# A change to a kernel

A Trainium2 kernel in raw Bass. Each change is traced through the code before it is run; then its result is given, and at the end why.

## The inputs

From the reference program:

~~~python
D_MODEL = 1024
BATCH = 1
SEQ = 128
DEPTH = 1
DEC_BATCH = 1
DEC_SEQ = 1024
PAST_LEN = 128
F32 = jnp.float32
GRID_W = 64
EPS = 1e-6
NEG = -1e30
M_HEADS = 4
M_WIDTH = D_MODEL // 2
M_DH = M_WIDTH // M_HEADS
M_CHUNK = 64
A_HEADS = 8
A_KV = 2
A_REP = A_HEADS // A_KV
A_DH = (D_MODEL // 2) // A_HEADS
WINDOW = 128
BLOCK = 128
ROPE_BASE = 10000.0
IN_SIZES = (M_WIDTH, M_WIDTH, M_WIDTH, M_WIDTH, 4 * M_HEADS, A_HEADS * A_DH, A_KV * A_DH, A_KV * A_DH)
IN_COLS = 4 * M_WIDTH + 4 * M_HEADS + (A_HEADS + 2 * A_KV) * A_DH
N_KEYS = 128
N_EXPERTS = N_KEYS * N_KEYS
P_HEADS = 8
P_DKEY = 256
P_HALF = P_DKEY // 2
P_TOPK = 16
P_TOKBLK = 128
kernel_name = 'hybrid_mlstm_swa_peer_diffusion_step'
_drawn_inputs = setup_inputs
def setup_inputs(seed: int = 0) -> dict:
    key = jax.random.key(seed)
    ks = jax.random.split(key, 28)
    def nrm(k, shape, s=1.0):
        return (s * jax.random.normal(k, shape)).astype(F32)
    gate_base = jnp.tile(jnp.repeat(jnp.array([0.0, 3.0], F32), M_HEADS), 2)
    return {
        'x_prompt': nrm(ks[0], (BATCH, SEQ, D_MODEL)),
        'x_sample': nrm(ks[1], (DEC_BATCH, DEC_SEQ, D_MODEL)),
        'c': nrm(ks[2], (DEC_BATCH, D_MODEL)),
        'cache_attn_k': nrm(ks[3], (DEC_BATCH, DEPTH, PAST_LEN, A_KV, A_DH)),
        'cache_attn_v': nrm(ks[4], (DEC_BATCH, DEPTH, PAST_LEN, A_KV, A_DH)),
        'state_mlstm_C': nrm(ks[5], (DEC_BATCH, DEPTH, 2, M_HEADS, M_DH, M_DH)),
        'state_mlstm_n': nrm(ks[6], (DEC_BATCH, DEPTH, 2, M_HEADS, M_DH)),
        'state_mlstm_m': nrm(ks[7], (DEC_BATCH, DEPTH, 2, M_HEADS)),
        'c_ctx': nrm(ks[8], (D_MODEL,)),
        'w_ada': nrm(ks[9], (DEPTH, D_MODEL, 6 * D_MODEL), D_MODEL ** -0.5),
        'b_ada': nrm(ks[10], (DEPTH, 6 * D_MODEL), 0.01),
        'norm1_g': 1.0 + nrm(ks[11], (DEPTH, D_MODEL), 0.05),
        'norm2_g': 1.0 + nrm(ks[12], (DEPTH, D_MODEL), 0.05),
        'w_in': nrm(ks[13], (DEPTH, D_MODEL, IN_COLS), D_MODEL ** -0.5),
        'b_gates': gate_base + nrm(ks[14], (DEPTH, 4 * M_HEADS), 0.5),
        'mh_norm_g': 1.0 + nrm(ks[15], (DEPTH, M_WIDTH), 0.05),
        'q_norm_g': 1.0 + nrm(ks[16], (DEPTH, A_DH), 0.05),
        'k_norm_g': 1.0 + nrm(ks[17], (DEPTH, A_DH), 0.05),
        'sink_logits': nrm(ks[18], (DEPTH, A_HEADS)),
        'w_out': nrm(ks[19], (DEPTH, D_MODEL, D_MODEL), D_MODEL ** -0.5),
        'peer_w_q': nrm(ks[20], (DEPTH, D_MODEL, P_HEADS * P_DKEY), D_MODEL ** -0.5),
        'peer_sub_a': nrm(ks[21], (DEPTH, N_KEYS, P_HALF), P_HALF ** -0.5),
        'peer_sub_b': nrm(ks[22], (DEPTH, N_KEYS, P_HALF), P_HALF ** -0.5),
        'peer_u': nrm(ks[23], (DEPTH, N_EXPERTS, D_MODEL), D_MODEL ** -0.5),
        'peer_v': nrm(ks[24], (DEPTH, N_EXPERTS, D_MODEL), P_HEADS ** -0.5),
    }
def setup_inputs(seed=0):
    import zlib
    import numpy as np
    out = dict(_drawn_inputs(seed))
    spreads = {}
    factors = {'state_mlstm_C': 5.638,
     'state_mlstm_n': 8.0,
     'state_mlstm_m': 8.0,
     'mh_norm_g': 3.198,
     'q_norm_g': 7.988,
     'sink_logits': 44.354}
    for name, (base, spread) in spreads.items():
        noise = np.random.default_rng([zlib.crc32(name.encode()), seed]).standard_normal(out[name].shape)
        drawn = base * np.exp(spread * noise) if base else spread * noise
        out[name] = __import__('jax').numpy.asarray(drawn.astype(out[name].dtype))
    for name, factor in factors.items():
        out[name] = (out[name] * factor).astype(out[name].dtype)
    return out
~~~

## The kernel

This version passes the check below. Parts that the changes do not touch are left out, as marked.

~~~python
from contextlib import ExitStack
from itertools import chain
import numpy as np
import concourse.bass as bass
from concourse import mybir
ALU = mybir.AluOpType
ACT = mybir.ActivationFunctionType
AX = mybir.AxisListType
F32 = mybir.dt.float32
U32 = mybir.dt.uint32
P = 128
D = 1024
KD = D // P
TILES = 9
COND = 2
MH, MW = 4, 512
AH, AKV, ADH = 8, 2, 64
# ... lines 18 to 24 stand in the diff
C_Q, C_K, C_V, C_O, C_A, C_R = (i * 512 for i in range(6))
REST = IN_COLS - C_R
EPS = 1e-6
NEG = -1e30
C1 = P + 1
NC = 2
TOKS = P // NC
ADA_LOADS = 2 * 16
SPAN = SLOTS // NC
class Names:
    pass
class Count:
    def __init__(self, eng, sem, per=0, t=0, tick=None):
        self.eng, self.sem, self.base, self.k, self.tick = eng, sem, t * per, 0, tick
    def link(self, ins):
        self.k += 1
        ins.then_inc(self.sem, 1)
        self.eng.wait_ge(self.sem, self.base + self.k)
        if self.tick is not None:
# ... lines 44 to 46 left out
CELL = MW + MH * C1
# ... lines 48 to 55 left out
def conditioning(nc, g, io):
# ... lines 57 to 59 left out
    with ExitStack() as ctx:
        def sb(name, shape, dt=F32):
            return ctx.enter_context(nc.sbuf_tensor(name, shape, dt))
        def sem(name):
            return ctx.enter_context(nc.semaphore(name))
# ... lines 65 to 81 left out
        with nc.Block() as block:
# ... lines 83 to 119 left out
            def _(pe):
# ... lines 121 to 137 left out
                for i, dst in enumerate((shiftT, scaleT)):
# ... lines 139 to 182 left out
def gate_rows(dve, g, t, c, both=None):
# ... lines 184 to 199 left out
    if both is None:
        dve.tensor_copy(g.mprev[0:32, bass.ds(t + 1, 1)], g.mx[0:32, end])
    dve.tensor_scalar(g.rows[0][96:96 + MH, cols], g.rows[0][0:MH, cols], g.cum[0:MH, end], None, ALU.add)
    if both is not None:
# ... lines 204 to 212 left out
def cell_kv(g, x):
    g.kk.append(x[:, 0:MW].rearrange("p (h n) -> p h n", h=MH))
    g.v1.append(x[:, MW:CELL].rearrange("p (h n) -> p h n", h=MH))
def cell_buffers(g, ssb):
# ... lines 217 to 221 left out
    g.num2 = ssb("ml_num", [P, 2, MH, C1])
    g.den = [ssb(f"ml_den{d}", [P, MH]) for d in range(2)]
    g.cs2 = ssb("ml_c", [P, 2, MH, C1])
# ... lines 225 to 228 left out
    g.kk, g.v1 = [], []
# ... lines 230 to 254 left out
def weighted_keys(pool, g, i, d):
    return pool.tensor_tensor(g.kk[i], g.kk[i], g.cols[d][:, 3, :].unsqueeze(2).to_broadcast([P, MH, P]), ALU.mult)
# ... lines 257 to 281 left out
def project_in(nc, g, io):
# ... lines 283 to 286 left out
    with ExitStack() as ctx:
        def sb(name, shape, dt=F32):
            return ctx.enter_context(nc.sbuf_tensor(name, shape, dt))
        def sem(name):
            return ctx.enter_context(nc.semaphore(name))
# ... lines 292 to 356 left out
        with nc.Block() as block:
# ... lines 358 to 433 left out
            def _(pool):
                pool.memset(gates[:], 0.0).then_inc(s_gz, 1)
                pool.memset(g.ends[:], 0.0).then_inc(s_gz, 1)
                pool.memset(kv_v[:, :, P:C1], 1.0).then_inc(s_gz, 1)
# ... lines 438 to 462 left out
            def _(pe):
# ... lines 464 to 474 left out
                def tile(t, par, first=False, last=False):
# ... lines 476 to 478 left out
                    for b, (c0, n) in enumerate(((C_A, 512), (C_R, REST), (C_Q, 512), (C_K, 512), (C_V, 512), (C_O, 512))):
# ... lines 480 to 482 left out
                        if b >= 3 or not first:
                            if b < 2:
                                pe.wait_ge(s_za, t * 4 - 2 + b)
                            elif b == 2:
                                pe.wait_ge(s_za, t * 4)
                            elif b < 5:
# ... lines 489 to 542 left out
            def _(act):
# ... lines 544 to 552 left out
                def tile(t, par, first=False, last=False):
# ... lines 554 to 572 left out
                    elif not first:
# ... lines 574 to 616 left out
            def _(dve):
# ... lines 618 to 718 left out
                        dve.scalar_tensor_tensor(ada_acc[cnd], ada_w[m % AW], g.silu[:, k, cnd:cnd + 1],
                                                 ada_b if k == 0 else ada_acc[cnd], ALU.mult, ALU.add).then_inc(s_a, 1)
                def ada_take(n):
                    dve.wait_ge(s_at, n + 1)
                    cols = akTp[:, 3 * P:3 * P + KD * COND].rearrange("p (k c) -> p k c", c=COND)
                    if PARTS[n] == 3:
                        dve.tensor_copy(g.shift[:, 1], cols).then_inc(s_ae, 1)
                    elif PARTS[n] == 4:
                        ca.link(dve.tensor_scalar(g.scale[:, 1], cols, 1.0, None, ALU.add))
                        dve.tensor_tensor(g.scale[:, 1], g.scale[:, 1],
                                          g.norms[:, 1].unsqueeze(2).to_broadcast([P, KD, COND]), ALU.mult).then_inc(s_ae, 1)
                    else:
                        for half in range(2):
                            for cnd in range(COND):
                                ins = dve.tensor_copy(junk[32 * cnd:32 * cnd + 1, half * 512:(half + 1) * 512],
                                                      xTp[half][32 * cnd:32 * cnd + 1, :])
                        ins.then_inc(s_ae, 1)
# ... lines 736 to 742 stand in the diff
    UNITS = 2 * TILES
    ML = 3 * UNITS
    LEAD = 6
    FIRST = 3
    NG = NSIDE // 4
    TURN = 6
    ROWS = TURN + 11
    PART = TURN + 28
    LEAD_STEPS = TURN + 24
    HQ = NSIDE // 2
# ... lines 753 to 758 stand in the diff
    def tiles(t):
        return (t, 0 if t == 0 else TILES - t)
    def second(t):
        return TURN + 14 if t else LEAD_STEPS - 11
    def parts(t):
        return ((0, 2), (2, 2), (4, 4)) if t == 0 else ((0, 4), (4, 4))
    def routed(t, i):
        return i + 1 + (t * 2 + 1 if t else 0)
    def pieces(heads):
        return 9 + 2 * heads
    def picks(t, i):
        if i == 0:
            return TURN + 11
        after = picks(t, i - 1) + pieces(parts(t)[i - 1][1])
        return max(after, second(t) + 11) if parts(t)[i][0] == PH // 2 else after
    def steps_ahead(t):
        return PART if t else LEAD_STEPS
    def steps_of(t):
        return picks(t, len(parts(t)) - 1) + pieces(PH // 2)
    def query_at(t, k):
        for half, at in enumerate((TURN, second(t))):
            if at <= k < at + 11:
                return half, k - at
        return None, 0
    def due(t, r):
        if t == STREAMED - 1:
            return r < WQ_AT
        return t == 0 and r < SUBS or 17 <= r < 23 or r >= 51 or r % 2
    def pace(t, r):
        if t == STREAMED - 1:
            return int(r < 17 or r >= WQ_AT - 1) + int(r >= 48 and r % 2)
        return 1 + int(t == 0 and r % 8 == 2)
    def buffer_of(m):
        if m < HQ:
# ... lines 793 to 799 stand in the diff
        return sum(buffer_of(i) == buffer_of(m) for i in range(m + 1))
    def kv_of(u):
        return (u + 2) % 3 if u >= 6 else u % 2
    def kv_loads(u):
        return sum(kv_of(i) == kv_of(u) for i in range(u + 1))
    def kv_next(u):
        for v in range(u + 1, UNITS):
            if kv_of(v) == kv_of(u):
                return (v,)
        return ()
    def cells_beside(k):
        return 2 if TURN + 4 <= k < TURN + 18 else 1
    def heads_before(t, context):
        return context + (t - 1) * AH
    def drive(begin, pair, mixer, route, mlstm):
        cells = mlstm()
        for _ in range(LEAD):
# ... lines 817 to 832 left out
            for r in range(PAIRS):
                pair(t, r)
                for _ in range(min(pace(t, r), left)):
                    next(steps)
                    left -= 1
                if due(t, r):
                    next(subs, None)
            for _ in range(left):
                next(steps)
    with ExitStack() as ctx:
        def sb(name, shape, dt=F32, **kw):
            return ctx.enter_context(nc.sbuf_tensor(name, shape, dt, **kw))
        def sem(name):
            return ctx.enter_context(nc.semaphore(name))
        def psum(name, shape=(P, 512)):
            return ctx.enter_context(nc.psum_tensor(name, list(shape), F32))
        qkT, kk, v1, cols, ew, num, den = g.qkT, g.kk, g.v1, g.cols, g.ew, g.num, g.den
# ... lines 850 to 855 stand in the diff
        pick_room = sb("fx_weighted_pick", [P, 2 * FILL * TOKS + TOKS])
        wsel = pick_room[:, 0:2 * FILL * TOKS].rearrange("p (s t) -> p s t", t=TOKS)
        pick = sb("fx_pick", [P, TOKS])
        dot = sb("fx_dot", [P, 2 * FILL])
        gelu = sb("fx_gelu", [P, 2 * FILL])
        eidx = [sb(f"fx_eidx{i}", [P, SLOTS], U32) for i in range(2)]
        gates = [sb(f"fx_gates{i}", [P, SLOTS]) for i in range(2)]
        subT = sb("rt_subT", [P, 2, P])
        hq2T = sb("rt_h2T", [P, KD, P])
        qT = [sb(f"rt_qT{i}", [P, 4, P]) for i in range(2)]
        sc = sb("rt_scores", [P, NSIDE, P])
        qs = sc[:, NSIDE // 2:NSIDE, :].rearrange("p s k -> p (s k)")
        x1r = sc[:, 0:NSIDE // 2, :].rearrange("p s k -> p (s k)")
        ss = sb("rt_ss", [P, 1])
        cand = sc[:].rearrange("p (h s) k -> p h (s k)", s=2)
        rest = sb("rt_rest", [P, 4, TOPK * TOPK])
        flat = rest[:].rearrange("p h k -> p (h k)")
# ... lines 873 to 875 left out
        c0 = [x[:, 0:MH * C1].rearrange("p (h n) -> p h n", h=MH) for x in early]
        srest = flat[:, 0:4 * P].rearrange("p (h k) -> p h k", h=4)
        val = sb("rt_val", [P, NSIDE, TOPK])
        idx = sb("rt_idx", [P, NSIDE, TOPK], U32)
# ... lines 880 to 882 left out
        psel = sb("rt_pos_part", [P, 2, SLOTS], U32)
        pself = sb("rt_pos_partf", [P, 2, SLOTS])
        iota = sb("rt_iota", [P, TOPK])
        ab = sb("rt_ab", [P, 2, SLOTS])
# ... lines 887 to 889 left out
        with g.early as early:
            def esb(name, shape, dt=F32):
                return early.enter_context(nc.sbuf_tensor(name, shape, dt, side="right"))
            wq = [esb(f"rt_wq{i}", [P, HALF])[:] for i in range(WQ)] + [x[:] for x in h2r[0]]
# ... lines 894 to 916 left out
        w_q = sb("rt_w_q", [P, KD, 2 * D], side="right")
# ... lines 918 to 924 left out
        R = [x[:].rearrange("p (h n) -> p h n", n=256) for x in (acc[1], qP[0], qP[1])]
# ... lines 926 to 931 left out
        s_gk = sem("ml_gk_ready")
# ... lines 933 to 938 left out
        s_t = sem("ml_inter_scaled")
        s_o = sem("ml_intra_done")
        s_n = sem("ml_num_ready")
        s_cd = sem("ml_c_done")
        s_cn = sem("ml_c_updated")
        s_mlc = sem("ml_dve_chain")
        s_den = sem("ml_den_ready")
        s_hd = sem("ml_h_ready")
# ... lines 947 to 985 left out
        s_xT = sem("rt_xn_turned")
        s_hTe = sem("rt_h2T_ready")
        s_h2p = sem("rt_h2_turned")
        s_h2a = sem("fx_h2_rows_act")
        s_h2d = sem("fx_h2_rows_dve")
        s_x1o = sem("at_x1_stored")
        s_att = sem("at_dve_chain")
        s_wq = [sem(f"rt_wq_in{i}") for i in range(4)] + g.s_w[2:4]
        wq_base = (0, 0, 0, 0) + (ADA_LOADS + W_IN_DONE,) * 2
        s_wqr = [sem(f"rt_w_q_in{i}") for i in range(2)]
        s_qd = sem("rt_query_done")
        s_qs = sem("rt_query_ready")
        s_qt = sem("rt_query_turned")
        s_qT = sem("rt_qT_ready")
        s_c = sem("rt_scores_done")
        s_cs = sem("rt_scores_ready")
        s_mid = sem("rt_dve_chain")
# ... lines 1003 to 1008 stand in the diff
        s_dot = sem("fx_dot_ready")
        s_gelu = sem("fx_gelu_ready")
        s_diag = sem("fx_weights_ready")
        s_acc = sem("fx_pair_done")
        s_gated = sem("fx_gated")
        s_out = sem("fx_out_ready")
        s_st = sem("fx_stored")
        with nc.Block() as block:
            @block.sync
            def _(sp):
                def load_head(t):
                    if t > 1:
                        sp.wait_ge(s_sc, heads_before(t, 2))
                    elif t:
                        sp.wait_ge(s_sc, 2)
                    sp.dma_start(aq[:].rearrange("p h n -> p (h n)"), g.aqT_dram[t]).then_inc(s_q, 16)
                    if t in (1, 2, TILES - 1):
# ... lines 1026 to 1028 left out
                def load_h(t):
# ... lines 1030 to 1032 left out
                    if t == 1:
                        sp.wait_ge(s_qd, NSIDE)
# ... lines 1035 to 1046 left out
                    sp.dma_start(cv[:], io.cache_v).then_inc(s_keys, 16)
                def mixer(t):
                    for k in range(SUBS):
                        if k == 2 and t == 0:
                            load_keys()
                        if k == 0 and t:
                            load_h(t)
                        if k == 2 and t:
                            sp.wait_ge(s_x1o, t * 16)
                            sp.wait_ge(s_xn, 1)
                            sp.dma_start(x1[:], io.x[t]).then_inc(s_x, 16)
                        if k == 10 and t + 1 < TILES:
                            load_head(t + 1)
                        if k == 14 and t:
                            store_x1(t)
                        yield
                def store_x1(t):
# ... lines 1064 to 1070 stand in the diff
                        i = buffer_of(m)
                        sp.dma_start(wq[i], io.w_q[k * P:(k + 1) * P, half * HALF:(half + 1) * HALF]
                                     ).then_inc(s_wq[i], 16)
                def route(t):
                    for k in range(steps_of(t)):
                        if k == 0 and t:
                            sp.wait_ge(s_route, routed(t, 0) - 1)
                            sp.wait_ge(s_x1o, t * 16 + 16)
                            sp.dma_start(x1r, g.x1_dram[t]).then_inc(s_xr, 16)
                        if k == 4 and t == 0:
                            store_x1(0)
                            chunk(HQ + 2)
                            chunk(HQ + 3)
                            sp.dma_start(gate1[:], g.gate_dram[1:1 + 1, :].to_broadcast([P, D])).then_inc(s_g1, 16)
                        half, j = query_at(t, k)
                        if half is not None and j < KD:
                            m = t * NSIDE + half * KD + j
                            for later in range(m + 1, m + 7):
                                if before(later) == m:
                                    chunk(later)
                        yield
                def load_x1(t):
                    sp.wait_ge(s_dot, (t + 1) * SLOTS)
                    sp.wait_ge(s_x1o, t * 16 + 16)
                    sp.dma_start(h2r[t % 2][0][:], g.x1_dram[t]).then_inc(s_xi, 16)
                def store_y(t):
# ... lines 1097 to 1102 stand in the diff
                def load_scores(u):
                    t, d = divmod(u, 2)
                    sp.wait_ge(s_qk, u - 1)
                    load_qkT(sp, g, d, tiles(t)[d])
                def load_sums(u):
                    t, d = divmod(u, 2)
                    if u >= 4:
                        sp.wait_ge(s_e, u - 3)
                    load_gate_sums(sp, g, d, tiles(t)[d])
                def load_values(u, after):
                    t, d = divmod(u, 2)
                    sp.wait_ge(s_o, after * 2 + 2)
                    sp.wait_ge(s_cd, after * 2 + 2)
                    if u == 6:
                        sp.wait_ge(s_den, after + 1)
                    load_kv(sp, g, kv_of(u), tiles(t)[d])
                def mlstm():
                    for u in range(UNITS + 1):
# ... lines 1121 to 1124 left out
                        if 0 < u < UNITS - 1:
                            load_scores(u + 1)
                        if u:
                            for v in kv_next(u - 1):
                                load_values(v, u - 1)
                        if u == 4:
                            load_values(6, u - 1)
                        if u == 2:
                            sp.dma_start(gate1[:], g.gate_dram[0:0 + 1, :].to_broadcast([P, D])).then_inc(s_g1, 16)
                        if u in (1, 2):
                            d = u - 1
                            end = P - 1 if d == 0 else 0
                            sp.wait_ge(s_so[d], 16)
                            sp.wait_ge(s_cn, 4 * u)
                            sp.dma_start(io.new_c[d], cs[d]).then_inc(s_so[d], 16)
                            sp.dma_start(io.new_m[d], g.mx[32 * d:32 * d + MH, end:end + 1]).then_inc(s_so[d], 16)
                        if 2 <= u < UNITS - 2:
                            load_sums(u + 2)
                        yield
# ... lines 1144 to 1149 stand in the diff
                        sp.wait_ge(s_gated, 2)
                        sp.dma_start(gate2[:], g.gate_dram[COND + 1:COND + 1 + 1, :].to_broadcast([P, D])).then_inc(s_g2, 16)
                    if t and r == 12:
                        store_y(t - 1)
                    if t == STREAMED - 1 and r == WQ_AT:
                        sp.wait_ge(s_qd, NSIDE * STREAMED)
                        sp.wait_ge(s_x1o, TILES * 16)
# ... lines 1157 to 1162 stand in the diff
                sp.wait_ge(g.s_aqT_out, 16 * TILES)
                load_head(0)
                for d in range(2):
                    sp.dma_start(c0[d], io.c0[d]).then_inc(s_so[d], 16)
                sp.dma_start(sink[:], io.sink).then_inc(s_small, 16)
                sp.dma_start(mhg[:], io.mh_g[0:1, :].rearrange("o (k p) -> p (o k)", p=P),
                             allow_slow_non_contiguous=True).then_inc(s_small, 16)
                load_h(0)
                sp.dma_start(x1[:], io.x[0]).then_inc(s_x, 16)
                drive(begin, pair, mixer, route, mlstm)
                load_x1(TILES - 1)
                for b in range(2):
                    hc = slice(b * 512, (b + 1) * 512)
                    sp.wait_ge(s_out, TILES + b)
                    sp.dma_start(io.y[TILES - 1][:, hc], h2r[(TILES - 1) % 2][0][:, hc]).then_inc(s_st, 16)
                for d in range(2):
                    sp.wait_ge(s_so[d], 48)
                sp.wait_ge(s_st, TILES * 16 + 16)
            @block.gpsimd
            def _(pool):
                c = Count(pool, s_pool)
                def mixer(t):
                    for k in range(SUBS):
                        if k == 4:
# ... lines 1187 to 1189 left out
                            else:
                                pool.wait_ge(s_hd, 2)
                                c.link(pool.tensor_tensor(hs, hd[0], hd[1], ALU.add))
                            pool.tensor_tensor(hq[:], hs, hs, ALU.mult).then_inc(s_hs, 1)
                        if k == 8:
                            pool.wait_ge(s_hr, t + 1)
                            pool.wait_ge(s_mo, t * 16 + 16)
                            hv = hs.rearrange("p (h n) -> p h n", h=MH)
                            c.link(pool.tensor_tensor(hv, hv, hr[:].unsqueeze(2).to_broadcast([P, MH, P]), ALU.mult))
                            pool.tensor_tensor(hs, hs, sg[:], ALU.mult).then_inc(s_mixm, 1)
                        yield
                def route(t):
                    for _ in range(steps_of(t)):
                        yield
                def fetch(n):
                    t, r = divmod(n, PAIRS)
                    for i, (first, heads) in enumerate(parts(t)):
                        if r == first * TOPK // NC:
# ... lines 1208 to 1214 stand in the diff
                def turn_rows(u):
                    t, d = divmod(u, 2)
                    ti = tiles(t)[d]
                    if u >= 4:
                        pool.wait_ge(s_col, u - 3)
                    pool.tensor_copy(g.rfix[d][:], g.rows[d][:, ti * P:ti * P + P]).then_inc(s_r, 1)
                def divided(u):
                    d = u % 2
                    if u >= 4:
                        pool.wait_ge(s_hst[d], 16 * (u // 2 - 1))
                    pool.wait_ge(s_den, u + 1)
                    pool.tensor_tensor(hd[d].rearrange("p (h n) -> p h n", h=MH), num[d][:, :, 0:P],
                                       den[d][:].unsqueeze(2).to_broadcast([P, MH, P]), ALU.mult).then_inc(s_hd, 1)
                def mlstm():
                    turn_rows(2)
                    for u in range(UNITS + 1):
# ... lines 1231 to 1237 stand in the diff
                            weighted_keys(pool, g, i, d).then_inc(s_gk, 1)
                        yield
                        if 2 <= u < UNITS:
                            pool.wait_ge(s_e, u - 1)
                            causal(pool, g, d).then_inc(s_em, 1)
                        if u:
                            divided(u - 1)
                        yield
                        yield
                def begin():
                    pool.wait_ge(s_hd, UNITS)
                    for d in range(2):
                        pool.wait_ge(s_hst[d], 16 * (TILES - 1))
                    for n in range(DEPTH):
                        fetch(n)
                def pair(t, r):
                    n = t * PAIRS + r
                    if n + DEPTH < TILES * PAIRS:
                        pool.wait_ge(s_acc, n + 1)
                        fetch(n + DEPTH)
# ... lines 1258 to 1261 left out
            def _(pe):
# ... lines 1263 to 1337 left out
                        if k == 9:
                            pe.wait_ge(s_mixm, t + 1)
                            pe.wait_ge(s_mixa, t + 1)
                            turn_all(lambda j: mix[:, j * P:(j + 1) * P], s_mT)
                        if 10 <= k < 14:
                            half, quarter = divmod(k - 10, 2)
                            if k == 10:
                                pe.wait_ge(s_wom, KD // 2)
                                pe.wait_ge(s_mTe, t * 2 + 2)
                            for j in range(4 * quarter, 4 * quarter + 4):
                                mm = pe.matmul(ST[half][:], mixT[:, j, :], w_out[:, j, half * 512:(half + 1) * 512],
                                               start=(j == 0), stop=(j == KD - 1))
                            if quarter:
                                mm.then_inc(s_wo_mm, 1)
                        yield
                def route(t):
                    banks = (qP if t else qP0,) * 2
# ... lines 1355 to 1366 stand in the diff
                        if k == 0 and half:
                            pe.wait_ge(s_h2a, (t + 1) * NC)
                            pe.wait_ge(s_h2d, (t + 1) * NC)
                        for b in range(2):
                            mm = pe.matmul(banks[half][b][:], hq2T[:, k, :], w[:, b * 512:(b + 1) * 512],
                                           start=(k == 0), stop=(k == KD - 1))
                        mm.then_inc(s_qd, 1)
                    def turn(half):
                        pe.wait_ge(s_qs, t * 2 + half + 1)
                        for j in range(8):
                            mm = pe.transpose(banks[half][j // 4][:, (j % 4) * P:(j % 4 + 1) * P], qs[:, j * P:(j + 1) * P], g.ident[:])
                        mm.then_inc(s_qt, 1)
                    def score(b):
                        if t == 0 and b == 0:
                            pe.wait_ge(s_keys, 64)
                        pe.wait_ge(s_qT, t * NG + b + 1)
                        if t * NG + b:
# ... lines 1384 to 1405 left out
                    for k in range(steps_of(t)):
# ... lines 1407 to 1409 left out
                        if half is not None:
# ... lines 1411 to 1422 left out
                    t, d = divmod(u, 2)
                    pe.wait_ge(s_r, u - 1)
                    if u >= 3:
                        pe.wait_ge(s_cols, u - 2)
                    if u == FIRST:
                        pe.matmul(misc[:, 2 * P:2 * P + 2 * MH * TILES], g.ones[:],
                                  ends[:].rearrange("p r h t -> p (r h t)"), start=True, stop=True)
                    gate_columns(pe, g, misc, d, tiles(t)[d], u < FIRST).then_inc(s_col, 1)
                def mlstm():
                    for u in range(UNITS + 1):
                        if u == UNITS:
                            yield
                            yield
                            yield
                            break
                        t, d = divmod(u, 2)
                        yield
# ... lines 1440 to 1446 stand in the diff
                            for j in range(2):
                                h = 2 * p + j
                                if t:
                                    mm = pe.matmul(R[p][:, j, 0:C1], qkT[d][:, h, :], (c0[d] if t == 1 else cs[d])[:, h, :],
                                                   start=True, stop=True)
                            if t:
                                mm.then_inc(s_i, 1)
                        if u:
                            pe.wait_ge(s_n, u * 2)
                        for h in range(MH):
                            mm = pe.matmul(sT[:, h, :], qkT[d][:, MH + h, :], qkT[d][:, h, :], start=True, stop=True)
                        mm.then_inc(s_qk, 1)
                        if 1 <= u < UNITS - 1:
# ... lines 1460 to 1475 stand in the diff
                                    pe.wait_ge(s_t, u * 2 - 3)
                            for j in range(2):
                                h = 2 * p + j
                                mm = pe.matmul((R[0], oE)[p][:, j, 0:C1], ew[d][:, h, :], v1[i][:, h, :], start=True, stop=True)
                            mm.then_inc(s_o, 1)
                        yield
                def begin():
                    pe.wait_ge(s_hd, UNITS)
                def pair(t, r):
                    if t and r == 0:
                        pe.wait_ge(s_gated, t * 2)
                    pe.wait_ge(s_diag, t * PAIRS + r + 1)
                    for b in range(2):
# ... lines 1489 to 1495 stand in the diff
                    mm.then_inc(s_acc, 1)
                drive(begin, pair, mixer, route, mlstm)
            @block.scalar
            def _(act):
                def mixer(t):
                    cnd = min(t, 1)
                    for k in range(SUBS):
                        if k == 6:
                            act.wait_ge(s_hm, t + 1)
                            act.activation(hr[:], hr[:], ACT.Sqrt).then_inc(s_hrt, 1)
                        if t == 0 and k == 1:
                            for h in range(AH):
                                cols_h = slice(h % 4 * P, (h % 4 + 1) * P)
                                if h == 0:
                                    act.wait_ge(s_nm, 1)
                                act.activation(s[h // 4][:, cols_h], ST[h // 4][:, cols_h], ACT.Exp, bias=nmx[:, h:h + 1],
                                               scale=float(ADH) ** -0.5, accum_out=rs[:, h:h + 1]).then_inc(s_p, 1)
# ... lines 1513 to 1535 left out
                def route(t):
                    banks = (qP if t else qP0,) * 2
                    qq = banks[0]
                    for k in range(steps_of(t)):
# ... lines 1540 to 1566 left out
                        if half is not None and j == 8:
                            act.wait_ge(s_qd, t * NSIDE + (half + 1) * KD)
# ... lines 1569 to 1571 left out
                        if half is not None and j == 9:
# ... lines 1573 to 1577 left out
                        for hh, at in enumerate((TURN, second(t))):
# ... lines 1579 to 1582 left out
                        for i, (first, heads) in enumerate(parts(t)):
# ... lines 1584 to 1587 left out
                def store_h(u):
# ... lines 1589 to 1591 left out
                    act.wait_ge(s_hd, u + 1)
                    act.dma_start(g.h_dram[d, tiles(t)[d]], hd[d]).then_inc(s_hst[d], 16)
                def exponentials(u):
# ... lines 1595 to 1597 left out
                    if u >= 4:
                        act.wait_ge(s_gk, u - 3)
# ... lines 1600 to 1608 left out
                def mlstm():
                    for u in range(UNITS + 1):
                        if u == UNITS:
# ... lines 1612 to 1618 left out
                        if u >= 2:
                            act.wait_ge(s_hd, u - 1)
                        for p in range(2 if u >= 2 else 0):
                            act.wait_ge(s_i, u * 2 - 3 + p)
                            for j in range(2):
                                h = 2 * p + j
                                last = act.activation(num[d][:, h, :], R[p][:, j, 0:C1], ACT.Copy,
                                                      scale=cols[d][:, 1, h:h + 1])
                            last.then_inc(s_t, 1)
                        if 1 <= u < UNITS - 1:
# ... lines 1629 to 1635 left out
                def pair(t, r):
                    n = t * PAIRS + r
                    sl = slice((NC * r) % (2 * FILL), (NC * r) % (2 * FILL) + NC)
                    act.wait_ge(s_dot, (n + 1) * NC)
                    act.activation(gelu[:, sl], dot[:, sl], ACT.Gelu_apprx_tanh).then_inc(s_gelu, 1)
                    act.wait_ge(s_fill, n * NC // FILL + 1)
# ... lines 1642 to 1647 left out
            def _(dve):
# ... lines 1649 to 1771 left out
                def choose(t):
                    c = cr
                    at = 0
                    for i, (first, heads) in enumerate(parts(t)):
# ... lines 1776 to 1835 left out
                def mlstm():
                    cm = Count(dve, s_mlc)
                    for u in range(UNITS + 1):
                        if u:
                            finish(u - 1, cm)
                        if u == UNITS:
# ... lines 1842 to 1844 left out
                            break
                        yield
                        yield
                        d = u % 2
                        dve.wait_ge(s_qk, u + 1)
                        if u >= 2:
                            dve.wait_ge(s_em, u - 1)
                        dve.tensor_tensor(ew[d], sT, ew[d], ALU.mult).then_inc(s_sT, 1)
                        yield
                def kept(u, h):
                    t, d = divmod(u, 2)
                    return cols[d][:, 4, h:h + 1] if u < FIRST else decay[:, d, h, tiles(t)[d]:tiles(t)[d] + 1]
                def finish(u, cm):
                    d = u % 2
                    if u >= 2:
                        dve.wait_ge(s_cols, u - 1)
                    if u in (2, 3):
# ... lines 1862 to 1869 stand in the diff
                            else:
                                dve.scalar_tensor_tensor(cs[d][:, h, :], held_c[:, h, :], kept(u, h),
                                                         R[2 - p][:, j, 0:C1], ALU.mult, ALU.add).then_inc(s_cn, 1)
                        dve.wait_ge(s_o, u * 2 + (p + 1))
                        nv = num[d][:, 2 * p:2 * p + 2, :]
                        if u < 2:
                            dve.tensor_copy(nv, (R[0], oE)[p][:, :, 0:C1]).then_inc(s_n, 1)
                        else:
                            dve.wait_ge(s_t, u * 2 - 3 + p)
                            dve.tensor_tensor(nv, nv, (R[0], oE)[p][:, :, 0:C1], ALU.add).then_inc(s_n, 1)
                    dve.wait_ge(s_n, u * 2 + 2)
                    if u >= 2:
                        dve.wait_ge(s_hd, u - 1)
                    cm.link(dve.scalar_tensor_tensor(den[d][:], num[d][:, :, P], -1.0, num[d][:, :, P], ALU.mult, ALU.max))
                    cm.link(dve.tensor_tensor(den[d][:], den[d][:], cols[d][:, 2, :], ALU.max))
                    dve.reciprocal(den[d][:], den[d][:]).then_inc(s_den, 1)
                def begin():
# ... lines 1887 to 1890 left out
                def close(t):
                    dve.wait_ge(s_acc, (t + 1) * PAIRS)
# ... lines 1893 to 1898 left out
                    dve.wait_ge(s_xi, t * 16 + 16)
                    xo = h2r[t % 2][0]
                    dve.tensor_tensor(xo[:], xo[:], h2r[t % 2][1][:], ALU.add).then_inc(s_out, 1)
                    dve.wait_ge(s_out, t + 1)
                def finish_tile(t):
                    xo, part = h2r[t % 2]
                    for b in range(2):
                        hc = slice(b * 512, (b + 1) * 512)
                        dve.wait_ge(s_acc, (t + 1) * PAIRS + b)
                        dve.tensor_tensor(part[:, hc], acc[b][:], gate2[:, hc], ALU.mult).then_inc(s_gated, 1)
                        dve.wait_ge(s_gated, t * 2 + 1 + b)
                        dve.wait_ge(s_xi, t * 16 + 16)
                        dve.tensor_tensor(xo[:, hc], xo[:, hc], part[:, hc], ALU.add).then_inc(s_out, 1)
                def pair(t, r):
                    n = t * PAIRS + r
                    if r == 0:
                        dve.wait_ge(s_h2a, (t + 1) * NC)
# ... lines 1916 to 1929 stand in the diff
                                                 scale=1.0, scalar=0.0, op0=ALU.mult, op1=ALU.add,
                                                 accum_out=dot[:, col:col + 1]).then_inc(s_dot, 1)
                    if t and r == 0:
                        close(t - 1)
                    if t and r == 8:
                        add_x1(t - 1)
                dve.wait_ge(s_const, 1)
                drive(begin, pair, mixer, route, mlstm)
                finish_tile(TILES - 1)
def program(nc, tensors):
    ctx = ExitStack()
    io = Names()
    io.x = tensors["x"]
    io.cond_cols = tensors["cond_cols"]
    io.w_ada = tensors["w_ada"]
    io.b_ada = tensors["b_ada"]
    io.norm_cols = tensors["norm_cols"]
    io.w_in = tensors["w_in"]
    io.b_gates = tensors["b_gates"]
    io.head_norm = tensors["head_norm"]
    io.trig = tensors["trig"]
    io.m0 = tensors["m0"]
    io.c0 = tensors["c0"]
    io.cache_kT = tensors["cache_kT"]
    io.cache_v = tensors["cache_v"]
    io.att_mask = tensors["att_mask"]
    io.sink = tensors["sink"]
    io.mh_g = tensors["mh_g"]
    io.w_out = tensors["w_out"]
    io.w_q = tensors["w_q"]
    io.subT = tensors["subT"]
    io.uv = tensors["uv"]
    io.y = tensors["y"]
    io.new_kv = tensors["new_kv"]
    io.new_c = tensors["new_c"]
    io.new_m = tensors["new_m"]
    with ctx:
        def sb(name, shape, dt=F32):
            return ctx.enter_context(nc.sbuf_tensor(name, shape, dt))
# ... lines 1969 to 1978 left out
        g.s_w = [ctx.enter_context(nc.semaphore(f"ada_w_then_{use}_in{j}")) for j, use in enumerate(uses)]
# ... lines 1980 to 2030 left out
def layout(inputs):
# ... lines 2032 to 2062 left out
    return {
# ... lines 2064 to 2080 left out
        "w_q": A["peer_w_q"][0],
# ... lines 2082 to 2084 left out
OUTS = {
    "y": (TILES, P, D),
    "new_kv": (P, 2 * AKV * ADH),
    "new_c": (2, P, MH, C1),
# ... lines 2089 to 2104 left out
    half = AKV * ADH
# ... lines 2106 to 2109 left out
~~~

## The check

Each version is built for the chip and then run in the instruction-level simulator with its race detector on. The run must end, and the outputs must be finite and agree with the reference within bounds. A version can fail by a data race, a semaphore race, a deadlock, NaN or inf, wrong values, a read of memory that it has not written, or a refusal by the build. The simulator fills memory that was never written with NaN and refuses most reads of bytes that still belong to an earlier tile.

## Change 1, to the kernel above

~~~diff
--- before.py
+++ after.py
@@ -18,7 +18,7 @@
 QKH = AH + AKV
 PH, TOPK = 8, 16
 SLOTS = PH * TOPK
-GROUP = 8
+GROUP = 6
 NSIDE = 2 * PH
 ADA = 6 * D
 IN_COLS = 4 * MW + QKH * ADH + AKV * ADH + 4 * MH
@@ -736,7 +736,6 @@
                 for t in range(TILES):
                     tile(t, t % 2, first=t == 0, seed=t == 1, last=t == TILES - 1)
 def mix_and_experts(nc, g, io):
-    GROUP = 8
     DEPTH = GROUP // NC
     PAIRS = SLOTS // NC
     SUBS = 15
@@ -753,6 +752,7 @@
     WQ_AT = 30
     WQ = 2
     STREAMED = 3
+    HELD = (3, 7, 11, 15)
     HALF = NSIDE // 2 * P
     FILL = 8
     LOW = -3.0e38
@@ -793,7 +793,9 @@
             return m % 4
         if m < NSIDE:
             return (0, 1, 4, 5)[m % 4]
-        return m % WQ
+        if m % NSIDE in HELD:
+            return None
+        return sum(i % NSIDE not in HELD for i in range(NSIDE, m)) % WQ
     def before(m):
         return max((i for i in range(m) if buffer_of(i) == buffer_of(m)), default=None)
     def loads(m):
@@ -850,6 +852,7 @@
         cs, hd, eb, ends, decay = g.cs, g.hd, g.eb, g.ends, g.decay
         g.state.close()
         ring = [sb(f"fx_ring{i}", [P, 2 * D]) for i in range(GROUP)]
+        held = [sb(f"rt_w_q_held{i}", [P, HALF]) for i in range(len(HELD))]
         h2r1 = [sb(f"fx_h2_1_{i}", [P, D]) for i in range(NC)]
         gate2 = sb("fx_gate2", [P, D])
         h2r = [[sb(f"fx_h2_0_{i}", [P, D]) for i in range(NC)], h2r1]
@@ -1003,6 +1006,7 @@
         s_gd = sem("rt_gate_diff")
         s_ge = sem("rt_gate_exp")
         s_route = sem("rt_route_done")
+        s_held = sem("rt_w_q_held_in")
         s_g = [sem(f"fx_fetched{i}") for i in range(GROUP)]
         s_xi = sem("fx_x1_in")
         s_fill = sem("fx_gates_filled")
@@ -1064,7 +1068,7 @@
                     sp.wait_ge(s_x1, t * 2 + 2)
                     sp.dma_start(g.x1_dram[t], x1[:]).then_inc(s_x1o, 16)
                 def chunk(m):
-                    if m < NSIDE * STREAMED:
+                    if m < NSIDE * STREAMED and buffer_of(m) is not None:
                         if before(m) is not None:
                             sp.wait_ge(s_qd, before(m) + 1)
                         k, half = m % KD, m // KD % 2
@@ -1097,6 +1101,7 @@
                     sp.wait_ge(s_out, t + 1)
                     sp.dma_start(io.y[t], h2r[t % 2][0][:]).then_inc(s_st, 16)
                 def begin():
+                    sp.wait_ge(s_hd, UNITS)
                     for d in range(2):
                         sp.wait_ge(s_hst[d], 16 * (TILES - 1))
                     sp.dma_start(gate2[:], g.gate_dram[COND:COND + 1, :].to_broadcast([P, D])).then_inc(s_g2, 16)
@@ -1144,6 +1149,10 @@
                         yield
                         yield
                 def pair(t, r):
+                    if t == 0 and r == 4:
+                        for i, m in enumerate(HELD):
+                            k, half = m % KD, m // KD
+                            sp.dma_start(held[i][:], io.w_q[k * P:(k + 1) * P, half * HALF:(half + 1) * HALF]).then_inc(s_held, 16)
                     if t and r == 2:
                         load_x1(t - 1)
                     if t == 1 and r == 4:
@@ -1157,6 +1166,8 @@
                         for half in range(2):
                             part = slice(half * HALF, (half + 1) * HALF)
                             for k in range(KD):
+                                if half * KD + k in HELD:
+                                    continue
                                 sp.dma_start(w_q[:, k, part], io.w_q[k * P:(k + 1) * P, part]).then_inc(s_wqr[half], 16)
                 sp.wait_ge(g.s_kv_out, 16 * TILES)
                 sp.wait_ge(g.s_qkT_out, 16 * TILES)
@@ -1208,7 +1219,7 @@
                             pool.wait_ge(s_route, routed(t, i))
                     for cg in range(NC):
                         i = r * NC + cg
-                        j = i % GROUP
+                        j = (t * SLOTS + i) % GROUP
                         pool.indirect_dma_start(out=ring[j][:], out_offset=None, in_=io.uv,
                                                 in_offset=bass.IndirectOffsetOnAxis(ap=eidx[t % 2][:, i:i + 1], axis=0),
                                                 ).then_inc(s_g[j], 16)
@@ -1231,7 +1242,7 @@
                         t, d = divmod(u, 2)
                         if 2 <= u < UNITS - 1:
                             turn_rows(u + 1)
-                        if 2 <= u < UNITS:
+                        if 2 <= u < UNITS - 2:
                             pool.wait_ge(s_cols, u - 1)
                             i = kv_of(u)
                             pool.wait_ge(s_ldk[i], W_IN_DONE + 16 * kv_loads(u))
@@ -1355,12 +1366,15 @@
                     qq = banks[0]
                     def query(half, k):
                         m = t * NSIDE + half * KD + k
-                        if t < STREAMED:
+                        if t and m % NSIDE in HELD:
+                            pe.wait_ge(s_held, 16 * len(HELD))
+                            w = held[HELD.index(m % NSIDE)]
+                        elif t < STREAMED:
                             i = buffer_of(m)
                             pe.wait_ge(s_wq[i], wq_base[i] + 16 * loads(m))
                             w = wq[i]
                         else:
-                            pe.wait_ge(s_wqr[half], 16 * KD)
+                            pe.wait_ge(s_wqr[half], 16 * (KD - len(HELD) // 2))
                             w = w_q[:, k, half * HALF:(half + 1) * HALF]
                         if k == 0 and half == 0:
                             pe.wait_ge(s_hTe, t * 2 + 2)
@@ -1440,7 +1454,9 @@
                         if t:
                             pe.wait_ge(s_ldq[d], t * 16 + 16)
                         if u:
-                            pe.wait_ge(s_cn, u * 4)
+                            pe.wait_ge(s_cn, min(u, UNITS - 2) * 4)
+                        if u == UNITS - 1:
+                            pe.wait_ge(s_n, u * 2 - 1)
                         if t == 1:
                             pe.wait_ge(s_so[d], 16)
                         for p in range(2):
@@ -1460,16 +1476,18 @@
                             columns(u + 1)
                         yield
                         if t:
-                            pe.wait_ge(s_gk, u - 1)
+                            if u < UNITS - 2:
+                                pe.wait_ge(s_gk, u - 1)
                             pe.wait_ge(s_ldk[kv_of(u)], W_IN_DONE + 16 * kv_loads(u))
                         i = kv_of(u)
                         for p in range(2):
                             if p and t:
                                 pe.wait_ge(s_t, u * 2 - 2)
-                            for j in range(2):
-                                h = 2 * p + j
-                                mm = pe.matmul(R[2 - p][:, j, 0:C1], kk[i][:, h, :], v1[i][:, h, :], start=True, stop=True)
-                            mm.then_inc(s_cd, 1)
+                            if u < UNITS - 2:
+                                for j in range(2):
+                                    h = 2 * p + j
+                                    mm = pe.matmul(R[2 - p][:, j, 0:C1], kk[i][:, h, :], v1[i][:, h, :], start=True, stop=True)
+                                mm.then_inc(s_cd, 1)
                             if p == 0:
                                 pe.wait_ge(s_sT, u + 1)
                                 if t:
@@ -1489,7 +1507,7 @@
                         for cg in range(NC):
                             i = r * NC + cg
                             mm = pe.matmul(acc[b][cg * TOKS:(cg + 1) * TOKS, :], wsel[:, i % (2 * FILL), :],
-                                           ring[i % GROUP][:, D + b * 512:D + (b + 1) * 512],
+                                           ring[(t * SLOTS + i) % GROUP][:, D + b * 512:D + (b + 1) * 512],
                                            start=(r == 0), stop=(r == PAIRS - 1))
                         if t == TILES - 1 and r == PAIRS - 1 and b == 0:
                             mm.then_inc(s_acc, 1)
@@ -1862,8 +1880,9 @@
                         dve.wait_ge(s_so[d], 48)
                     held_c = c0[d] if u in (2, 3) else cs[d]
                     for p in range(2):
-                        dve.wait_ge(s_cd, u * 2 + (p + 1))
-                        for j in range(2):
+                        if u < UNITS - 2:
+                            dve.wait_ge(s_cd, u * 2 + (p + 1))
+                        for j in range(2 if u < UNITS - 2 else 0):
                             h = 2 * p + j
                             if u < 2:
                                 dve.tensor_copy(cs[d][:, h, :], R[2 - p][:, j, 0:C1]).then_inc(s_cn, 1)
@@ -1916,14 +1935,14 @@
                         dve.wait_ge(s_h2d, (t + 1) * NC)
                     if (r * NC) % FILL == 0:
                         lo = (r * NC) % (2 * FILL)
-                        if n > DEPTH:
-                            dve.wait_ge(s_acc, n - DEPTH)
+                        if n > FILL // NC:
+                            dve.wait_ge(s_acc, n - FILL // NC)
                         dve.tensor_tensor(wsel[:, lo:lo + FILL, :], pick[:].unsqueeze(1).to_broadcast([P, FILL, TOKS]),
                                           gates[t % 2][:, r * NC:r * NC + FILL].unsqueeze(2).to_broadcast([P, FILL, TOKS]),
                                           ALU.mult).then_inc(s_fill, 1)
                     for cg in range(NC):
                         i = r * NC + cg
-                        j = i % GROUP
+                        j = (t * SLOTS + i) % GROUP
                         col = i % (2 * FILL)
                         dve.wait_ge(s_g[j], 16 * ((t * SLOTS + i) // GROUP + 1))
                         dve.tensor_tensor_reduce(out=ring[j][:, 0:D], in0=ring[j][:, 0:D], in1=h2r[t % 2][cg][:],
~~~

### Trace

1. Hunks in order.
- Global `GROUP` 8 to 6, the local `GROUP = 8` removed, so `DEPTH` = 3.
- `HELD = (3, 7, 11, 15)`. `buffer_of` gives None for those chunks from tile 1 on and renumbers the rest over wq[0] and wq[1].
- Four SBUF tensors `held`; semaphore `s_held`.
- `chunk` skips None. SP `begin` waits `s_hd`. SP `pair(0, 4)` loads `held`. The w_q load skips held chunks.
- Ring index becomes `(t * SLOTS + i) % GROUP` on Pool, PE and DVE.
- Pool `weighted_keys`, PE state matmuls and DVE state updates are dropped for u = 16, 17. `s_gk`, `s_cd`, `s_cn` and `s_n` waits change with them.
- PE `query` picks `held`, and its `s_wqr` count drops.
- The wsel refill waits on `n - FILL // NC`.

2. Space. A ring buffer is 2·1024·4 = 8192 bytes per partition. Eight took 65536; six take 49152. `held` adds 4·1024·4 = 16384, giving 65536 again. It sits directly after the ring, so later allocations on that side keep their addresses. Semaphores: two fewer `s_g`, one more `s_held`.

3. Ring slots and counts. Does the index match `16 * ((t * SLOTS + i) // GROUP + 1)`? Global 0 is slot 0, count 16. Tile 1, i = 0 is global 128: slot 2, wait 16·22. Slot 2 receives 2, 8, ..., 128, which is 22 fetches. The last global, 1151, is slot 5, with count 192. With the old `i % GROUP` this would break, as 128 is not a multiple of 6; all three users were changed.

4. Ring reuse. `begin` fetches pairs 0 to 2, slots 0 to 5. `pair` n waits `s_acc >= n + 1`, then fetches n+3 into the slots of pair n. PE increments `s_acc` after both halves of the pair, and PE waited `s_diag`, behind ACT's `s_dot` wait, so DVE's access to the slot is finished too. Each slot semaphore has one DMA in flight. The final n that fetches is 572, fetching 575. The lookahead shrinks from 4 to 3, so `s_route` is needed later, not earlier.

5. Refill of wsel. A refill at n = 8 writes slots 0 to 7, last read by pairs 0 to 3; it waits `s_acc >= 4`. At n = 12 slots 8 to 15 need pairs 4 to 7: wait 8. n = 4 writes fresh slots and skips the wait. With `DEPTH` = 3 the old form would ask for 5 at n = 8; the replacement keeps the old value of 4.

6. Streamed chunks. m = 16, 17, 18 give buffers 0, 1, 0; 19 is None; 20, 21, 22 give 1, 0, 1; 23 is None; 24 gives 0. Predecessors: before(16) = 12, before(17) = 13, before(18) = 16, before(20) = 17, before(21) = 18. Distances are at most 4, inside `range(m + 1, m + 7)`. For a held m = 19, before(23) is 19 through None == None, but `chunk(23)` does nothing. `loads(m)` counts the same numbering that SP loads, so PE waits agree. Each overwrite waits `s_qd >= before + 1`, the PE read of the old chunk. Past 47 nothing loads.

7. Held contents. m = 3, 7, 11, 15 load (k, half) = (3,0), (7,0), (3,1), (7,1), and PE's `m % NSIDE` is half·8 + k, so `HELD.index` finds the right one. Shape [P, 1024] accepts `w[:, b*512:...]`. The wait is 64 for four DMAs, the full sum. For t = 0 the first branch is off and chunks 3 to 15 still stream. For t >= 3 w_q lacks two chunks per half: six loads, 96 = 16·(8−2). The unwritten w_q pieces are never selected.

8. Could PE wait on `s_held` before SP reaches r = 4? Tile 0 has steps_of = 43 + 17 = 60 and 30 steps ahead, and route(1) asks for chunk 19 only at its step 9. Lines 817 to 832 are left out, but SP's way to `pair(0, 4)` does not wait on chunk 19: its tile-0 `s_qd` waits name earlier chunks, and PE's route(0) does not use `held`. No cycle shows.

9. Memory under `held`. It overlays state released by `g.state.close()`. Does SP know that the recurrence is finished? `begin` now waits `s_hd >= 18` and the `s_hst` counts. The last `s_hd` follows `s_den`, then both `s_n`, which follow `s_o` and `s_t`; `s_t` follows `s_i`, so PE reads of `cs` are finished. DVE waited `s_so` 48 for the state stores. Can the new wait deadlock? `s_hst` at its old count already needed the last `store_h`, which waits `s_hd`; nothing extra is required.

10. Dropped state work. `s_gk` rises for u = 2 to 15: total 14. ACT `exponentials(17)` asks for 17−3 = 14. PE waits on it only to u = 15, value 14. `s_cd` ends at 32; `load_values(17, 14)` asks 30 and `load_values(16, 13)` asks 28, and `kv_next` yields nothing for 15 or above. `s_cn` ends at 64; PE waits min(u, 16)·4 = 64 for u = 16 and 17. DVE's `s_cd` waits vanish with the increments.

11. Orders carried by the removed waits. At u = 17 PE rewrites R[0], which DVE reads in `finish(16)` at p = 0. Old `s_cn` covered that; now `pe.wait_ge(s_n, 33)` does, the count after `finish(16)` p = 0. R[1] at u = 17: ACT read it for unit 16, and PE still executes `pe.wait_ge(s_t, u * 2 - 2)` = 30 in unit 16. DVE's last R[1] and R[2] reads are unit 15, covered by `s_cn` 64. oE and sT follow `s_n >= 34`. The Trainium skill (PSUM page) makes two engines in one bank and quadrant an error; these waits separate them. `finish(16)` p = 0 needs `s_o` 33 and `s_t` 29, both from unit 16, so there is no cycle.

12. v1 for units 16 and 17: PE still waits `s_ldk`, which covers the direct load. DVE still waits `s_cols`. State after units 16 and 17 has no reader: unit 16 reads `cs[0]` from unit 14, unit 17 reads `cs[1]` from unit 15, and new_c is stored at u = 1, 2.

13. Weighing. Global `GROUP` might be used in unprinted text; none of the printed uses conflicts. The riskiest new access is the unit 17 write of R[0], closed by `pe.wait_ge(s_n, u * 2 - 1)`; next is the DMA into `held`, closed by the new `s_hd` wait. No fault was found, so the forecast is that the version should pass.

Verdict before the run: it passes the check (chance of passing: 89 in 100).

### Result

The version passed the check. It also gave the right result on a Trainium2 chip.

## Why change 1 passed

A near version failed with a data race:

~~~text
PsumBankConflict: PSUM bank conflict (core 0): PE WRITE(fx_acc1) and the earlier DVE READ(fx_acc1) both use PSUM bank 1, partitions 0-31, and nothing orders them: the earlier instruction is DVE instruction #631 and engine PE is only synchronized with DVE instructions through #628.
Prior Instruction I-17825 : DVE TensorTensor wait:S[ml_inter_scaled]>=29 out=[dt.float32@ml_num_set:[[1032, 128], [1, 258]]] in=[dt.float32@ml_num_set:[[1032, 128], [1, 258]], dt.float32@fx_acc1_set:[[512, 128], [256, 2], [1, 129]]] op=AluOpType.add  update:S[ml_num_ready]++1
[cut]
~~~

From that version to this one:

~~~diff
--- before.py
+++ after.py
@@ -1456,4 +1456,6 @@
                         if u:
                             pe.wait_ge(s_cn, min(u, UNITS - 2) * 4)
+                        if u == UNITS - 1:
+                            pe.wait_ge(s_n, u * 2 - 1)
                         if t == 1:
                             pe.wait_ge(s_so[d], 16)
~~~

The easiest place to break was the final recurrence unit. The change drops DVE's state updates for the last two units, so `s_cn` ends at 64 and PE waits `min(u, UNITS - 2) * 4`. The old wait at u = 17 was 68. It covered DVE's last state update in `finish(16)`, which DVE issues after the p = 0 addition that reads `R[0]`. `R[0]` is `acc[1]`, the `fx_acc1` of the message.

With 64, PE is only ordered after `finish(15)` and can rewrite `R[0]` while that addition reads it. The near version lacks `pe.wait_ge(s_n, u * 2 - 1)`. Its message names exactly this: PE's write of `fx_acc1` against a DVE TensorTensor add that waits `ml_inter_scaled` >= 29, which is `u * 2 - 3 + p` for u = 16, p = 0, and then raises `ml_num_ready`.

The new wait asks for 33: 32 from units 0 to 15, plus the increment of that very addition. It comes before the `R[p]` matmuls. The producer needs `s_o` 33 and `s_t` 29, both raised from unit 16, so no cycle arises. The ordering need comes from the PSUM page and the message; the counts come from the code.

The trace in hindsight. The forecast was right. Step 11 decided it: it found the order lost at u = 17 and gave the closing line with its value, 33, which the near run confirms. The recounts hold: ring count 22 for global 128, last fetching n 572, `s_gk` 14, `s_cd` 32, `s_cn` 64, 60 steps for tile 0, 96 for `s_wqr`. Step 8 rested on the left-out lines 817 to 832, and step 9 on the placing of `held` over released state, which is likely but not printed. Step 13 left open other uses of the global `GROUP`. The pass settles these doubts for the checker, and the chip gave the right result too.

To carry over. When work is removed from the last trips of a pipelined loop and its semaphore wait is capped, check which other reads of a shared PSUM bank on the same engine that wait used to order, and find a remaining increment at or after each of them.
